# A change to a kernel

A Trainium2 kernel in raw Bass. Each change is traced through the code before it is run; then its result is given, and at the end why.

## The inputs

From the reference program:

~~~python
D_MODEL = 1024
BATCH = 1
SEQ = 1024
DEPTH = 2
DEC_BATCH = 8
DEC_SEQ = 8
PAST_LEN = 2048
PAGE_SIZE = 128
CONV_DIM = D_MODEL // 4
CONV_GROUPS = 4
CONV_W = 3
HG_WIDTH = D_MODEL // 4
HG_HEADS = 4
HG_DK = HG_WIDTH // HG_HEADS
HG_DV = HG_WIDTH // HG_HEADS
HG_CHUNK = 64
ATT_WIDTH = D_MODEL // 2
HEAD_DIM = 64
N_HEADS = ATT_WIDTH // HEAD_DIM
N_KV = 4
KV_WIDTH = N_KV * HEAD_DIM
IDX_HEADS = 8
IDX_DIM = 32
TOPK_MAX = 256
Q_BLOCK = 128
MIX_WIDTH = CONV_DIM + HG_WIDTH + ATT_WIDTH
N_MEM = 256
X_HEADS = 4
X_HEAD_DIM = 128
X_WIDTH = X_HEADS * X_HEAD_DIM
D_FF = 4 * D_MODEL
ROPE_THETA = 10000.0
LN_EPS = 1e-5
DN_ALPHA = (2 * DEPTH) ** 0.25
DN_BETA = (8 * DEPTH) ** -0.25
SPLIT_SIZES = (CONV_DIM, CONV_DIM, CONV_DIM, HG_WIDTH, HG_WIDTH, HG_WIDTH, HG_WIDTH,
               ATT_WIDTH, KV_WIDTH, KV_WIDTH, IDX_HEADS * IDX_DIM, IDX_DIM, IDX_HEADS)
SPLIT_POINTS = tuple(int(s) for s in np.cumsum(SPLIT_SIZES)[:-1])
N_IN = sum(SPLIT_SIZES)
F32 = jnp.float32
~~~

The reference program's inputs, by name, type and shape:

~~~text
x_prompt: float32 [1, 1024, 1024]
x_sample: float32 [8, 8, 1024]
cache_k: float32 [2, 160, 128, 4, 64]
cache_v: float32 [2, 160, 128, 4, 64]
cache_kidx: float32 [2, 160, 128, 32]
state_hgrn: float32 [2, 8, 4, 64, 64]
state_conv: float32 [2, 8, 2, 256]
cache_mem_k: float32 [2, 8, 256, 4, 128]
cache_mem_v: float32 [2, 8, 256, 4, 128]
page_table: int32 [8, 16]
mem_prompt: float32 [1, 256, 1024]
w_in: float32 [2, 1024, 3112]
w_conv: float32 [2, 3, 256]
hg_lb_logits: float32 [2, 256]
hg_norm: float32 [2, 256]
w_out: float32 [2, 1024, 1024]
ln1_g: float32 [2, 1024]
ln1_b: float32 [2, 1024]
w_xq: float32 [2, 1024, 512]
w_xk: float32 [2, 1024, 512]
w_xv: float32 [2, 1024, 512]
w_xo: float32 [2, 512, 1024]
ln2_g: float32 [2, 1024]
ln2_b: float32 [2, 1024]
w_up: float32 [2, 1024, 4096]
w_down: float32 [2, 4096, 1024]
ln3_g: float32 [2, 1024]
ln3_b: float32 [2, 1024]
~~~

## The kernel

This version passes the check below. Parts that the changes do not touch are left out, as marked.

~~~python
from contextlib import ExitStack, contextmanager
import concourse.bass as bass
from concourse import mybir
F32 = mybir.dt.float32
F32R = mybir.dt.float32r
BF16 = mybir.dt.bfloat16
U8 = mybir.dt.uint8
I32 = mybir.dt.int32
ALU = mybir.AluOpType
ACT = mybir.ActivationFunctionType
AX = mybir.AxisListType.X
P = 128
D = 1024
DEPTH = 2
SEQ = 1024
DB, DT = 8, 8
NS = DB * DT
TOK = SEQ + NS
NT = SEQ // P + 1
KC = D // P
# ... lines 21 to 26 left out
NMEM, XH, XD = 256, 4, 128
# ... lines 28 to 50 left out
OFF = {}
# ... lines 52 to 54 left out
    OFF[_name] = _n
    _n += _w
NARENA = _n
NHEAD = OFF["W"]
RR = OFF["S"]
class Chain:
    def __init__(self, eng, sem):
        self.eng, self.sem, self.n = eng, sem, 0
# ... lines 63 to 72 left out
def build(nc, i, o):
    ctx = ExitStack()
    with ctx:
        ctx.enter_context(nc.allow_non_contiguous_dma(reason="small parameter rows"))
        ar = ctx.enter_context(nc.sbuf_tensor("arena", [P, NHEAD], F32))
        cst = ctx.enter_context(nc.sbuf_tensor("cst", [P, NCST], F32))
        cst16 = ctx.enter_context(nc.sbuf_tensor("cst16", [P, NCST16], BF16))
        msk = ctx.enter_context(nc.sbuf_tensor("msk", [P, NMASK], U8))
        par = ctx.enter_context(nc.sbuf_tensor("par", [P, NPAR], F32))
        small = ctx.enter_context(nc.sbuf_tensor("small", [P, 192], F32))
        pages = ctx.enter_context(nc.sbuf_tensor("pages", [1, DB * NPG], I32))
        krow = ctx.enter_context(nc.sbuf_tensor("kidx_rows", [P, 2 * NPG + 1], I32))
        kvrow = ctx.enter_context(nc.sbuf_tensor("kv_rows", [P, DB * NPG], I32))
        ps = ctx.enter_context(nc.psum_tensor("ps", [P, 8 * 512], F32))
        sems, stacks, rest = [], [ctx], {}
        s_kit = ctx.enter_context(nc.semaphore("cached_kidx"))
        s_kvp = [ctx.enter_context(nc.semaphore(f"kv_gathered{n}")) for n in range(3)]
        def sem(name):
            s = stacks[-1].enter_context(nc.semaphore(name))
            sems.append(s)
            return s
        def at(region, off, *dims):
            n = 1
            for x in dims:
                n *= x
            base = (OFF[region] if isinstance(region, str) else region) + off
            if base < NHEAD:
                v = ar[:, base:base + n]
            else:
                v = rest["f32"][:, base - NHEAD:base - NHEAD + n]
            if len(dims) == 2:
                v = v.rearrange("p (a b) -> p a b", a=dims[0])
            if len(dims) == 3:
                v = v.rearrange("p (a b c) -> p a b c", a=dims[0], b=dims[1])
            if len(dims) == 4:
                v = v.rearrange("p (a b c d) -> p a b c d", a=dims[0], b=dims[1], c=dims[2])
            return v
        def cs(name):
            return cst[:, CST[name][0]:CST[name][1]]
        def bank(n, w=512):
            return ps[:, n * 512:n * 512 + w]
# ... lines 114 to 128 left out
        with nc.Block() as block:
            @block.sync
            def _(sp):
                sp.dma_start(cst[:, :], i["cst"]).then_inc(s_c, 16)
                sp.dma_start(at("A", 0, NCST16 + NMASK), i["cst_narrow"]).then_inc(s_cn, 16)
# ... lines 134 to 146 left out
            def _(dve):
# ... lines 148 to 151 left out
                dve.tensor_copy(cst16[:, :], at("A", 0, NCST16)).then_inc(s_cn, 1)
                dve.wait_ge(s_cn, 17)
                dve.tensor_copy(cst16[NS:P, 128 + TOK:], at("A", 0, NCST16)[0:NS, 128 + TOK:])
                dve.tensor_copy(msk[:, :], at("A", NCST16, NMASK))
# ... lines 156 to 176 left out
            def _(pool):
                pool.iota(krow[:, 2 * NPG:], [[0, 1]], base=0, channel_multiplier=1).then_inc(s_ki, 1)
# ... lines 179 to 183 left out
        def clear_all():
            with nc.Block() as block:
                @block.gpsimd
                def _(pool):
                    lo = min(s.num for s in sems)
                    hi = max(s.num for s in sems)
                    pool.sem_clear(range(lo, hi + 1))
        @contextmanager
        def own_semaphores():
            env["counts"] = {"dve": 0, "act": 0, "pool": 0}
            with ExitStack() as part:
                stacks.append(part)
                yield
                clear_all()
            del stacks[-1]
        env = dict(nc=nc, i=i, o=o, at=at, cs=cs, bank=bank, tcol=tcol, ps=ps, sem=sem, ident=ident, ident16=ident16,
                   start16=start16, spread=spread, causal=causal, own=own, lb_tab=lb_tab, lb=lb, oml=oml,
                   eps_t=eps_t, w_idx=w_idx, stat=stat, chd=chd, cha=cha, chp=chp, s_kit=s_kit, s_kvp=s_kvp, krow=krow[:, 0:2 * NPG], kvrow=kvrow, msk=msk, par=par, pages=pages)
        clear_all()
        with nc.Fori(0, DEPTH) as layer:
            env["layer"] = layer
            with nc.sbuf_tensor("arena_rest", [P, NARENA - NHEAD], F32) as rest["f32"]:
                with own_semaphores():
                    index_block(env)
                    mixer_block(env)
                    attend_block(env)
                with own_semaphores():
                    out_block(env)
                    cross_block(env)
            with (own_semaphores(), nc.sbuf_tensor("ffn_raw", [P, FFN_RAW], F32) as rest["f32"],
                  nc.sbuf_tensor("ffn_parts", [P, FFN_PARTS], F32R) as env["parts"]):
                ffn_block(env)
        s_yo = sem("y_out")
        with nc.Block() as block:
            @block.sync
            def _(sp):
                X = at("X", 0, NT, D)
                sp.dma_start(o["y_prompt"][0].rearrange("(t p) d -> p t d", p=P), X[:, 0:NT - 1, :]).then_inc(s_yo, 16)
                sp.dma_start(o["y_sample"].rearrange("b t d -> (b t) d"), X[0:NS, NT - 1, :]).then_inc(s_yo, 16)
# ... lines 223 to 232 left out
def topk(e, dve, ch):
    S, M = e["at"]("S", 0, SOFF + SW), e["at"]("M", 0, 2304 + SW)
# ... lines 235 to 288 left out
def lay(x, layer):
    return x[bass.ds(layer, 1)]
# ... lines 291 to 306 left out
def index_block(e):
    nc, i, o, at, bank, tcol, sem, layer = (e[k] for k in ("nc", "i", "o", "at", "bank", "tcol", "sem", "layer"))
    ident, w_idx, ps = e["ident"], e["w_idx"], e["ps"]
    X = at("X", 0, NT, D)
# ... lines 311 to 315 left out
    WD, WS = at("C", 3520, 512), at("C", 4032, 4, NS)
# ... lines 317 to 324 left out
    S = at("S", 0, SOFF + SW)
# ... lines 326 to 334 left out
    s_tp, s_ta, s_td = sem("xt_done"), sem("xt_copied_act"), sem("xt_copied_dve")
    s_zp, s_zi, s_ro, s_qp, s_qk = (sem(n) for n in ("zidx_done", "zidx_copied", "roped", "qk_turned", "qk_copied"))
    s_qb, s_qz = sem("sample_q_spread"), sem("sample_q_zeroed")
    s_wd, s_wt, s_ws = sem("sample_w_spread"), sem("sample_w_turned"), sem("sample_w_copied")
# ... lines 339 to 341 left out
    with nc.Block() as block:
        @block.sync
        def _(sp):
            sp.dma_start(wb, lay(i["w_in"], layer).rearrange("l (k p) n -> p (l k) n", p=P)[:, :, A_QI:NIN]
                         ).then_inc(s_w, 16)
            sp.dma_start(e["par"][:, :], lay(i["params"], layer).rearrange("l p n -> (l p) n")).then_inc(s_par, 16)
            sp.dma_start(o["y_prompt"][0].rearrange("(t p) d -> p t d", p=P), X[:, 0:NT - 1, :]).then_inc(s_xo, 16)
            sp.dma_start(o["y_sample"].rearrange("b t d -> (b t) d"), X[0:NS, NT - 1, :]).then_inc(s_xo, 16)
# ... lines 350 to 361 left out
        def _(pe):
            for t in range(NT):
                R = rows(t)
                for half in range(2):
# ... lines 366 to 371 left out
                    ins.then_inc(s_tp, 1)
            pe.wait_ge(s_w, 16)
            def turn(t):
# ... lines 375 to 380 left out
                ins.then_inc(s_qp, 1)
# ... lines 382 to 419 left out
            pe.wait_ge(s_wd, 1)
# ... lines 421 to 439 left out
            def sample_sum(n):
                a, g = n // 2, n % 2
                pe.wait_ge(s_zr, n + 1)
                for rr_ in range(2):
                    half = a // 2
# ... lines 445 to 455 left out
        def _(act):
            ch = chains(e, act, "act")
            for t in range(NT):
                act.wait_ge(s_tp, 2 * t + 1)
                act.copy(XT[:, 0:4, tcol(t)], bank((2 * t) % 4).rearrange("p (c n) -> p c n", c=4)[:, :, 0:rows(t)]
                         ).then_inc(s_ta, 1)
            def qk(t):
                act.wait_ge(s_qp, t + 1)
                act.copy(QKI[:, :, tcol(t)], bank(6 + t % 2, 384).rearrange("p (c n) -> p c n", c=3)[:, :, 0:rows(t)]
                         ).then_inc(s_qk, 1)
            def relu(n):
# ... lines 467 to 473 left out
                act.activation(r[0:R, n % 2, 0:4 * w].rearrange("p (h s) -> p h s", h=4),
                               ps[0:R, 2048 * set_of(n):2048 * set_of(n) + 2048].rearrange(
                                   "p (h s) -> p h s", h=4)[:, :, 0:w], ACT.Relu).then_inc(s_sr, 1)
            for t in range(NT):
# ... lines 478 to 482 left out
                act.copy(zi[0:R, t % 2, 0:288], bank(4 + t % 2, 296)[0:R, 0:288]).then_inc(s_zi, 1)
# ... lines 484 to 489 left out
            act.copy(WS.rearrange("p a s -> p (a s)"), bank(5, 4 * NS)).then_inc(s_ws, 1)
            for n in range(own_step, len(steps)):
                relu(n)
            for n in range(8):
# ... lines 494 to 496 left out
                act.activation(rs[:, n % 2, :], ps[:, 1024 * (n % 2):1024 * (n % 2) + 1024], ACT.Relu).then_inc(s_zr, 1)
            act.wait_ge(s_zd, 8)
            act.copy(S[:, SOFF:SOFF + HALF], ps[:, 2048:3072]).then_inc(s_ss, 1)
# ... lines 500 to 510 left out
        def _(dve):
            ch = chains(e, dve, "dve")
            for t in range(NT):
                dve.wait_ge(s_tp, 2 * t + 2)
# ... lines 515 to 548 left out
            for t in range(NT):
# ... lines 550 to 559 left out
                if t >= 2:
                    dve.wait_ge(s_qp, t - 1)
# ... lines 562 to 565 left out
                if t == NT - 1:
                    dve.tensor_tensor(WD[0:NS].rearrange("p (b h q) -> p b h q", b=DB, h=IH),
# ... lines 568 to 570 left out
                                      ALU.mult).then_inc(s_wd, 1)
# ... lines 572 to 581 left out
            dve.engine_nop().then_inc(s_qb, 1)
# ... lines 583 to 589 left out
SEG = [(0, 384), (384, 768), (768, TOK)]
# ... lines 591 to 596 left out
def mixer_block(e):
    nc, i, o, at, bank, tcol, sem, layer = (e[k] for k in ("nc", "i", "o", "at", "bank", "tcol", "sem", "layer"))
# ... lines 599 to 638 left out
    YT = at("A", 0, KC, TOK)
# ... lines 640 to 661 left out
    def diff(eng, ch, L, c):
# ... lines 663 to 672 left out
        eng.engine_nop().then_inc(s_D[c], 1)
# ... lines 674 to 682 left out
    with nc.Block() as block:
# ... lines 684 to 893 left out
        def _(act):
# ... lines 895 to 916 left out
            for n in range(2):
                for t in range(NT):
# ... lines 919 to 925 left out
                    else:
                        act.copy(zk[0:R, u % 2, :], bank(6 + u % 2)[0:R, :]).then_inc(s_ue, 1)
# ... lines 928 to 935 left out
            for t in range(NT):
                u, R = 2 * NT + t, rows(t)
                act.wait_ge(s_up, u + 1)
                act.copy(GI[0:R, t, :], bank(6 + u % 2, 256)[0:R, :]).then_inc(s_ue, 1)
# ... lines 940 to 957 left out
            def k_turned(t):
# ... lines 959 to 962 left out
                act.copy(KHT[0:R, t % 2, :], bank(4, 256)[0:R, :]).then_inc(s_ke, 1)
# ... lines 964 to 995 left out
        def _(pool):
# ... lines 997 to 1006 left out
            pool.engine_nop().then_inc(s_cu, 1)
            def rotate(n, t, w):
# ... lines 1009 to 1029 left out
                else:
# ... lines 1031 to 1043 left out
                    pool.engine_nop().then_inc(s_rot, 1)
# ... lines 1045 to 1065 left out
            pool.engine_nop().then_inc(s_cv, 1)
# ... lines 1067 to 1069 left out
            def mult(L):
# ... lines 1071 to 1078 left out
                pool.engine_nop().then_inc(s_G, 1)
# ... lines 1080 to 1085 left out
            pool.memset(at("W", 6016, 1536), 0.0).then_inc(s_hz, 1)
# ... lines 1087 to 1111 left out
        def _(dve):
# ... lines 1113 to 1120 left out
            dve.engine_nop().then_inc(s_tk, 1)
# ... lines 1122 to 1128 left out
            dve.engine_nop().then_inc(s_kk, 1)
# ... lines 1130 to 1134 left out
            dve.engine_nop().then_inc(s_b, 1)
# ... lines 1136 to 1144 left out
            dve.engine_nop().then_inc(s_kd, 1)
# ... lines 1146 to 1162 left out
            def state(t):
# ... lines 1164 to 1179 left out
                for c in range(2):
                    x = S0[:, :, c, :]
                    last = E0[:, c, SEQ:TOK].rearrange("p (b s) -> p b s", b=DB)[:, :, DT - 1:DT]
# ... lines 1183 to 1200 left out
            for k in range(len(work)):
# ... lines 1202 to 1212 left out
                if k == 2:
                    dve.wait_ge(s_e0, 1)
                    ch(dve.tensor_tensor(QT, GQ, E0, ALU.mult))
                    dve.engine_nop().then_inc(s_qs, 1)
# ... lines 1217 to 1230 left out
def attend_block(e):
    nc, i, o, at, bank, tcol, sem, layer = (e[k] for k in ("nc", "i", "o", "at", "bank", "tcol", "sem", "layer"))
    ident, ident16 = e["ident"], e["ident16"]
    qT, kT, V = at("X", 0, 4, TOK), at("X", 4 * TOK, 2, TOK), at("X", 6 * TOK, NT, 256)
    YT = at("A", 0, KC, TOK)
# ... lines 1236 to 1246 left out
    for n, (t, c) in enumerate(units):
        W = (t + 1) * P
# ... lines 1249 to 1273 left out
    def place_free(eng, b, half):
        if b >= 2:
            eng.wait_ge(s_zp, 2 * (b // 2 - 1) + half + 1)
    with nc.Block() as block:
# ... lines 1278 to 1300 left out
        def _(pe):
# ... lines 1302 to 1348 left out
            def sample_scores(bp):
                for k in range(5):
# ... lines 1351 to 1363 left out
                    for b2 in range(2):
                        for pair in range(2):
                            r0 = 32 * (2 * b2 + pair)
# ... lines 1367 to 1391 left out
            def sample_values(bp, g):
                turned_copied(5 * bp + g)
                for k in range(4 if g < 4 else 1):
                    j = 4 * g + k
                    for b2 in range(2):
                        for pair in range(2):
                            r0 = 32 * (2 * b2 + pair)
# ... lines 1399 to 1426 left out
        def _(act):
            def exp(n, hh):
                t, c = units[n]
                W = (t + 1) * P
                act.wait_ge(s_tt, 2 * (of_unit[n][-1] + 1))
                x = Pb[:, buf(n), hh, 0:W]
                last = len(of_unit[n]) - 1
                act.activation(x, x, ACT.Exp, bias=NM[:, buf(n), hh, last:last + 1], scale=-1.0,
                               accum_out=RS[:, buf(n), hh:hh + 1]).then_inc(s_ex, 1)
            def copy_turned(q):
# ... lines 1437 to 1440 left out
                act.copy(PT[:, q % 4, 0:len(tiles) * P], bank(4 + q % 2, len(tiles) * P)).then_inc(s_ga, 1)
            def copy_out(t):
                act.wait_ge(s_pv, groups_of[4 * t + 3][-1] + 1)
                act.copy(YT[:, 4:8, tcol(t)], bank(6 + t % 2).rearrange("p (c s) -> p c s", c=4)).then_inc(s_ye, 1)
# ... lines 1445 to 1472 left out
        def _(dve):
# ... lines 1474 to 1483 left out
            dve.engine_nop().then_inc(s_qa, 1)
# ... lines 1485 to 1498 left out
            def scale(n, hh):
                W = (units[n][0] + 1) * P
# ... lines 1501 to 1559 left out
class Norm:
    def __init__(self, e, name, X, lnt):
        self.e, self.X, self.g, self.b = e, X, lnt[:, 0:D], lnt[:, D:2 * D]
        sem = e["sem"]
# ... lines 1564 to 1568 left out
    def load(self, sp, n, layer):
        sp.dma_start(self.g, lay(self.e["i"]["ln"], layer)[:, n, :].broadcast_to([P, D])).then_inc(self.in_, 16)
        sp.dma_start(self.b, lay(self.e["i"]["ln"], layer)[:, n + 1, :].broadcast_to([P, D])).then_inc(self.in_, 16)
# ... lines 1572 to 1603 left out
    def unit_rows(self, ch, dve, t):
# ... lines 1605 to 1611 left out
        x = self.X[0:R, t, :]
        dve.tensor_scalar(x, x, self.mv[0:R, 4 * k:4 * k + 1], b, ALU.subtract, ALU.mult).then_inc(self.unit, 1)
    def pool(self, ch, pool, t):
        R = rows(t)
        x = self.X[0:R, t, :]
        if t == 0:
            pool.wait_ge(self.in_, 32)
        pool.wait_ge(self.unit, t + 1)
        ch(pool.tensor_tensor(x, x, self.g[0:R], ALU.mult))
        pool.tensor_tensor(x, x, self.b[0:R], ALU.add).then_inc(self.ready, 1)
XQW = 2048 + XH * TOK + 11776
def out_block(e):
    nc, i, o, at, bank, tcol, sem, layer = (e[k] for k in ("nc", "i", "o", "at", "bank", "tcol", "sem", "layer"))
    ident, ps = e["ident"], e["ps"]
    X, YT = at("X", 0, NT, D), at("A", 0, KC, TOK)
    WO = at("W", 0, KC, D)
    MV, MKT = at(RR, 0, 2, 512), at(RR, 1024, XH, NMEM)
    MK = at(RR, 2048, 2, 512)
    MT = at(RR, 3072, KC, NMEM)
# ... lines 1631 to 1637 stand in the diff
    with nc.Block() as block:
# ... lines 1639 to 1649 stand in the diff
            sp.dma_start(MT, i["memT"].rearrange("(k p) m -> p k m", p=P)).then_inc(s_m[0], 16)
            sp.dma_start(WK, w("w_xk")).then_inc(s_m[1], 16)
            sp.dma_start(WV, w("w_xv")).then_inc(s_m[2], 16)
            sp.dma_start(at(RR, XQW, KC, 512), w("w_xq")).then_inc(s_wq, 16)
            sp.wait_ge(s_me, 4)
            sp.dma_start(lay(o["mem_k"], layer).rearrange("l b (m p) d -> p (l b m) d", p=P), MK).then_inc(s_mo, 16)
            sp.dma_start(lay(o["mem_v"], layer).rearrange("l b (m p) d -> p (l b m) d", p=P), MV).then_inc(s_mo, 16)
            sp.wait_ge(s_mo, 32)
        @block.tensor
        def _(pe):
# ... lines 1660 to 1667 left out
            def turn(t):
                R = rows(t)
                pe.wait_ge(ln.ready, t + 1)
                if t:
                    pe.wait_ge(s_he, 2 * t)
                for half in range(2):
                    for c in range(4):
                        k = 4 * half + c
                        ins = pe.transpose(bank(4 + half)[:, c * P:c * P + R], X[0:R, t, k * P:(k + 1) * P],
                                           ident[0:R, 0:R])
                    ins.then_inc(s_ht, 1)
            for t in range(NT):
# ... lines 1680 to 1691 stand in the diff
            pe.wait_ge(s_m[0], 16)
            memory(0)
            memory(1)
            pe.wait_ge(s_oa, NT - 1)
# ... lines 1696 to 1705 left out
        def _(act):
            ch = chains(e, act, "act")
            act.preload_act_table_set("natural_log_exp_and_others")
            def memory(n):
                act.wait_ge(s_mp, n + 1)
                act.copy((MK, MV)[n // 2][:, n % 2, :], bank((6, 7, 2, 3)[n])).then_inc(s_me, 1)
            def hcopy(t):
                for half in range(2):
                    act.wait_ge(s_ht, 2 * t + half + 1)
                    act.copy(YT[:, 4 * half:4 * half + 4, tcol(t)],
                             bank(4 + half).rearrange("p (c s) -> p c s", c=4)[:, :, 0:rows(t)]).then_inc(s_he, 1)
# ... lines 1717 to 1738 left out
        def _(dve):
            ch = chains(e, dve, "dve")
            ch.mark(dve.tensor_scalar(e["kvrow"][:, :], e["kvrow"][:, :], float(NPHYS * P), None, ALU.add))
            dve.wait_ge(s_xi[0], 16)
            dve.wait_ge(s_xi[1], 16)
            for t in range(NT + 1):
# ... lines 1745 to 1752 left out
                if t:
                    ln.unit_rows(ch, dve, t - 1)
            keep(e, ch, "dve")
def cross_block(e):
    nc, i, o, at, bank, tcol, sem, layer = (e[k] for k in ("nc", "i", "o", "at", "bank", "tcol", "sem", "layer"))
    ident, ps = e["ident"], e["ps"]
    X, HT = at("X", 0, NT, D), at("A", 0, KC, TOK)
    WQ, WO = at(RR, XQW, KC, 512), at("W", 4096, 4, D)
    MV, MKT = at(RR, 0, 2, 512), at(RR, 1024, XH, NMEM)
    QX = at(RR, 2048, XH, TOK)
    r0 = 2048 + XH * TOK
    QM = at(RR, r0, DB, XH, NS)
    SK = [at(*x, XH, NMEM) for x in ((RR, r0 + 2048), (RR, r0 + 3072), ("W", 0), ("W", 1024))]
    SV = [at(*x, 2, 512) for x in ((RR, r0 + 4096), (RR, r0 + 5120), ("W", 2048), ("W", 3072))]
    Pb, PT = at(RR, r0 + 6144, 2, XH * NMEM), at(RR, r0 + 8192, 2 * XH, P)
# ... lines 1768 to 1774 stand in the diff
        "xs_done", "xs_batch", "xs_max", "xs_exp", "xp_scaled", "xp_turned", "xp_copied", "xo_done", "xo_copied",
        "xproj_done", "xproj_added", "h2_turned", "h2_copied"))
    s_gv, s_ge, s_gt, s_gc, s_l8 = (sem(n) for n in (
        "xo_rows_done", "xo_rows_copied", "xo_rows_turned", "xo_picked_dve", "ln2_sample_rows"))
    SV += [x.rearrange("p h m -> p (h m)").rearrange("p (a n) -> p a n", a=2) for x in SK]
    PB8 = at(RR, r0 + 8192, 2, DB, XH * DT)
    OG = Pb[:, 1, :].rearrange("p (g n) -> p g n", g=2)
    def pick(h):
        src = ps[:, 1024:2048].rearrange("p (g h j r q) -> p g h j r q", g=2, h=XH, j=4, r=XH)[:, :, h, :, h, :]
        return OT[:, h, 0:NS].rearrange("p (g j q) -> p g j q", g=2, j=4), src
    with nc.Block() as block:
        @block.sync
        def _(sp):
            sp.dma_start(WO, lay(i["w_xo"], layer).rearrange("l (k p) n -> p (l k) n", p=P)).then_inc(s_wo, 16)
            ln.load(sp, 2, layer)
            def keys_in(b):
                sp.dma_start(SK[b % 4], lay(i["mem_kT"], layer)[:, b].rearrange("l h d m -> d (l h) m")
                             ).then_inc(s_sk[b % 4], 16)
            def values_in(b):
                sp.dma_start(SV[b], lay(i["mem_v"], layer)[:, b].rearrange("l (a p) d -> p (l a) d", p=P)
                             ).then_inc(s_sv[b % 4], 16)
            for b in range(4):
                keys_in(b)
                values_in(b)
            for b in range(4, DB):
                sp.wait_ge(s_sb, b - 3)
                keys_in(b)
# ... lines 1802 to 1807 stand in the diff
            for c in range(XH):
                if c >= 2:
                    pe.wait_ge(s_qe, c - 1)
                for k in range(KC):
                    for n, (a, b) in enumerate(SEG):
                        ins = pe.matmul(bank(3 * (c % 2) + n, b - a), WQ[:, k, c * P:(c + 1) * P], HT[:, k, a:b],
                                        start=(k == 0), stop=(k == KC - 1))
                ins.then_inc(s_qp, 1)
            pe.wait_ge(s_qe, XH)
            def scores(t):
# ... lines 1818 to 1824 left out
                else:
                    pe.wait_ge(s_qm, 1)
                    for b in range(DB):
# ... lines 1828 to 1832 left out
                        ins.then_inc(s_sb, 1)
                ins.then_inc(s_sp, 1) if t < NT - 1 else None
            def turn(t):
                R = rows(t)
                if t < NT - 1:
                    pe.wait_ge(ln.ready, t + 1)
                else:
                    pe.wait_ge(s_l8, 1)
                for half in range(2):
                    if 2 * t + half >= 1:
                        pe.wait_ge(s_he, 2 * t + half)
# ... lines 1844 to 1847 left out
            def turn_p(t):
# ... lines 1849 to 1855 left out
                ins.then_inc(s_tp, 1)
            def values(t):
# ... lines 1858 to 1866 left out
                else:
                    pe.wait_ge(s_ex, NT)
                    for g in range(2):
# ... lines 1870 to 1877 left out
                        ins.then_inc(s_gv, 1)
# ... lines 1879 to 1883 left out
            def project(t):
# ... lines 1885 to 1890 left out
                if t == 0:
                    pe.wait_ge(s_wo, 16)
# ... lines 1893 to 1912 left out
        def _(act):
            ch = chains(e, act, "act")
            act.preload_act_table_set("natural_log_exp_and_others")
            for c in range(XH):
                act.wait_ge(s_qp, c + 1)
# ... lines 1918 to 1921 left out
            def exp(t):
                R, k = rows(t), t % 2
                act.wait_ge(s_mx, t + 1)
                if t >= 2:
                    act.wait_ge(s_tp, t - 1)
# ... lines 1927 to 1931 left out
            def hcopy(t):
                for half in range(2):
                    act.wait_ge(s_ht, 2 * t + half + 1)
# ... lines 1935 to 1937 left out
            for t in range(NT + 3):
                if t < NT:
# ... lines 1940 to 1942 left out
                    act.wait_ge(s_tp, t + 1)
                    if t:
                        act.wait_ge(s_pv, t)
                    if t < NT - 1:
                        act.copy(PT, ps[:, 1024:2048].rearrange("p (n s) -> p n s", n=8)).then_inc(s_te, 1)
# ... lines 1948 to 1958 left out
                    else:
                        for g in range(2):
                            act.wait_ge(s_gv, g + 1)
                            act.copy(OG[:, g, :], bank(g)).then_inc(s_ge, 1)
                        act.wait_ge(s_xp, t)
                        act.wait_ge(s_gt, 1)
                        for h in range(2):
                            act.copy(*pick(h)).then_inc(s_pe, 1)
# ... lines 1967 to 1972 left out
        def _(pool):
            ch = chains(e, pool, "pool")
            ch(pool.memset(at(RR, r0, DB * XH * NS), 0.0))
            pool.wait_ge(s_qe, XH)
# ... lines 1977 to 1980 left out
            pool.engine_nop().then_inc(s_qm, 1)
# ... lines 1982 to 1985 left out
        def _(dve):
            ch = chains(e, dve, "dve")
            def rowmax(t):
# ... lines 1989 to 1991 left out
                else:
                    dve.wait_ge(s_sb, DB)
# ... lines 1994 to 2006 left out
            for t in range(NT + 2):
# ... lines 2008 to 2015 left out
                if 1 <= t <= NT:
# ... lines 2017 to 2021 left out
                    ln.stats(ch, dve, t - 1)
                if t >= 2 and t != NT:
                    ln.unit_rows(ch, dve, t - 2)
            x = X[0:NS, NT - 1, :]
            dve.wait_ge(ln.in_, 32)
            dve.wait_ge(ln.unit, NT)
            ch(dve.tensor_tensor(x, x, ln.g[0:NS], ALU.mult))
            dve.tensor_tensor(x, x, ln.b[0:NS], ALU.add).then_inc(s_l8, 1)
            keep(e, ch, "dve")
FFC = 2
FFG = DFF // (FFC * P)
FFN_RAW = KC * FFC * P + TOK
FFN_PARTS = 2 * (KC * TOK + FFC * TOK + FFC * D + KC * P)
LN3_POOL = [0, 1, 2, 3, 4, 6]
def ffn_block(e):
    nc, i, o, at, bank, tcol, sem, layer = (e[k] for k in ("nc", "i", "o", "at", "bank", "tcol", "sem", "layer"))
    ps = e["ps"]
    X, HT = at("X", 0, NT, D), at("A", 0, KC, TOK)
    WU = [at(NHEAD, 0, KC, FFC * P), at("A", 0, KC, FFC * P)]
    WD = at("A", 2048, FFC, D)
    SQ = [at("A", 4096, TOK), at(NHEAD, 2048, TOK)]
    ln = Norm(e, "ln3", X, at("A", 4096 + TOK, 2 * D))
    parts, n = [], 0
    for c, w in ((KC, TOK), (FFC, TOK), (FFC, D), (KC, P)):
        parts.append([e["parts"][:, n + k * c * w:n + (k + 1) * c * w].rearrange("p (a b) -> p a b", a=c)
                      for k in range(2)])
# ... lines 2048 to 2055 stand in the diff
    with nc.Block() as block:
        @block.sync
        def _(sp):
            wu = lay(i["w_up"], layer).rearrange("l (k p) n -> p (l k) n", p=P)
            wd = lay(i["w_down"], layer).rearrange("l (k p) n -> p (l k) n", p=P)
            def up_in(g, n):
# ... lines 2062 to 2068 stand in the diff
            up_in(1, 1)
            with sp.Fori(0, FFG // 2 - 1) as g2:
                for n in range(2):
                    sp.wait_ge(s_uh, g2 * (4 * FFC) + (n + 1) * (2 * FFC))
                    sp.nop()
                    up_in(g2 * 2 + (n + 2), n)
                    sp.wait_ge(s_dl, g2 * (2 * FFC) + (n + 1) * FFC)
                    sp.nop()
                    down_in(g2 * 2 + (n + 1))
            sp.wait_ge(s_dl, (FFG - 1) * FFC)
            down_in(FFG - 1)
        @block.tensor
        def _(pe):
            with pe.Fori(0, FFG // 2) as g2:
                for n in range(2):
                    for c in range(FFC):
                        if c == 0:
                            pe.wait_ge(s_ad, g2 * (2 * NT) + (n * NT + AD0 - 1))
# ... lines 2087 to 2099 stand in the diff
                        R, b0 = rows(t), (6, 0)[t % 2]
                        for u, d in ((UH, DH), (UH, DL), (UL, DH)):
                            for a in range(2):
                                ins = pe.matmul(bank(b0 + a)[0:R, :], u[:, c, tcol(t)],
                                                d[:, c, 512 * a:512 * a + 512],
                                                start=(c == 0 and u is UH and d is DH),
                                                stop=(c == FFC - 1 and u is UL))
                        return ins
                    pe.wait_ge(s_ql, g2 * (6 * FFC) + (3 * (FFC * n + 1)))
                    pe.wait_ge(s_ad, g2 * (2 * NT) + (n * NT + AD0))
                    down(0, 0)
                    down(1, 0)
                    for t in range(NT):
                        if t % 3 == 0:
                            pe.wait_ge(s_ql, g2 * (6 * FFC) + (3 * (FFC * n + FFC - 1) + t // 3 + 1))
                        if t >= 2:
                            pe.wait_ge(s_ad, g2 * (2 * NT) + (n * NT + t - 1 + AD0))
                            down(t, 0)
                        down(t, 1).then_inc(s_dn, 1)
# ... lines 2119 to 2154 stand in the diff
                    ln.act(act, ch, t)
                if t:
                    ln.unit_act(act, t - 1)
            keep(e, ch, "act")
# ... lines 2159 to 2166 stand in the diff
                        pool.wait_ge(s_hi, g2 * (4 * FFC) + (2 * (FFC * n + c) + half + 1))
                        ks = slice(4 * half, 4 * half + 4)
                        pool.tensor_tensor(WL[:, ks, :], WU[n][:, ks, c * P:(c + 1) * P], WH[:, ks, :], ALU.subtract
                                           ).then_inc(s_uh, 1)
                    def down_low(c):
                        pool.wait_ge(s_dhi, g2 * (2 * FFC) + (FFC * n + c + 1))
                        pool.tensor_tensor(DL[:, c, :], WD[:, c, :], DH[:, c, :], ALU.subtract).then_inc(s_dl, 1)
# ... lines 2174 to 2178 left out
                    up_low(1, 1)
            for t in LN3_POOL:
                ln.pool(ch, pool, t)
            keep(e, ch, "pool")
# ... lines 2183 to 2196 stand in the diff
                ch.mark(dve.tensor_scalar(X[0:R, t, :], X[0:R, t, :], ALPHA, None, ALU.mult))
            ch.wait()
            def group(g2, n, last):
                dve.wait_ge(s_ad, g2 * (2 * NT) + (n * NT + AD0))
                for c in range(FFC):
                    def low(b):
                        x, y = SEG[b]
                        dve.wait_ge(s_qh, g2 * (6 * FFC) + (3 * (FFC * n + c) + b + 1))
                        dve.tensor_tensor(UL[:, c, x:y], SQ[c][:, x:y], UH[:, c, x:y], ALU.subtract
                                          ).then_inc(s_ql, 1)
                    for b, (x, y) in enumerate(SEG):
                        z = SQ[c][:, x:y]
                        dve.wait_ge(s_rl, g2 * (6 * FFC) + (3 * (FFC * n + c) + b + 1))
                        dve.tensor_tensor(z, z, z, ALU.mult).then_inc(s_sq, 1)
                        if b:
                            low(b - 1)
                    low(2)
                for t in range(NT):
                    R = rows(t)
                    dve.wait_ge(s_dn, g2 * (2 * NT) + (n * NT + t + 1 + DN0))
                    b0 = (6, 0)[t % 2] * 512
                    dve.tensor_tensor(X[0:R, t, :], X[0:R, t, :], ps[0:R, b0:b0 + 1024], ALU.add).then_inc(s_ad, 1)
                    if last:
                        dve.wait_ge(s_ad, (FFG - 1) * NT + t + 1 + AD0)
                        ln.stats(ch, dve, t)
                        if t:
                            ln.unit_shift(ch, dve, t - 1)
# ... lines 2224 to 2245 left out
    for n, half in ((64, 32), (32, 16)):
# ... lines 2247 to 2323 left out
~~~

## The check

Each version is built for the chip and then run in the instruction-level simulator with its race detector on. The run must end, and the outputs must be finite and agree with the reference within bounds. A version can fail by a data race, a semaphore race, a deadlock, NaN or inf, wrong values, a read of memory that it has not written, or a refusal by the build. The simulator fills memory that was never written with NaN and refuses most reads of bytes that still belong to an earlier tile. The race detector takes semaphore waits and drains, with what follows from them, as order. Queue order serves between TensorE's matmuls and transposes, except in the row-tile case below; on another engine it does not order a compute instruction's write after an earlier compute instruction's read, whatever the distance. It also counts as data races, when nothing orders them, two engines on one PSUM bank and 32-partition quadrant, reads included; two matmuls from different row tiles of one tiling mode into one bank and quadrant; and two Pool instructions in which different Q7 cores both read or both write the same 16 partitions, the cores being counted from each operand's start partition. A wait on an engine's compute instruction covers its earlier compute instructions. Most reads of SBUF or PSUM bytes last written under another tensor's name are refused, padding included.

## Change 1, to the kernel above

~~~diff
--- before.py
+++ after.py
@@ -1631,7 +1631,7 @@
     WK, WV = at(RR, 5120, KC, 512), at(RR, 9216, KC, 512)
     ln = Norm(e, "ln1", X, at(RR, 13312, 2 * D))
     s_m = [sem(f"mem_in{n}") for n in range(3)]
-    s_wo, s_xi = [sem(f"w_out{n}") for n in range(2)], [sem(f"x_back{n}") for n in range(2)]
+    s_wo, s_xi = [sem(f"w_out{n}") for n in range(6)], [sem(f"x_back{n}") for n in range(2)]
     s_mp, s_me, s_mt, s_mte, s_mo = (sem(n) for n in ("mem_done", "mem_copied", "mem_turned", "mem_turn_copied", "mem_out"))
     s_op, s_oa, s_ht, s_he = (sem(n) for n in ("out_done", "out_added", "h_turned", "h_copied"))
     s_wq = e["s_wq"] = sem("w_xq")
@@ -1639,11 +1639,12 @@
         @block.sync
         def _(sp):
             w = lambda n: lay(i[n], layer).rearrange("l (k p) n -> p (l k) n", p=P)
-            sp.dma_start(WO[:, 0:4, :], w("w_out")[:, 0:4, :]).then_inc(s_wo[0], 16)
+            for k in range(4):
+                sp.dma_start(WO[:, k:k + 1, :], w("w_out")[:, k:k + 1, :]).then_inc(s_wo[k], 16)
             heads = lay(i["w_out"], layer)[:, 512:].rearrange("l (c h g d) n -> h g d (l c) n", c=2, h=2, g=2)
-            for h in range(2):
-                for g in range(2):
-                    sp.dma_start(WO[64 * h:64 * h + 64, 4 + g:8:2, :], heads[h, g]).then_inc(s_wo[1], 16)
+            for g in range(2):
+                for h in range(2):
+                    sp.dma_start(WO[64 * h:64 * h + 64, 4 + g:8:2, :], heads[h, g]).then_inc(s_wo[4 + g], 16)
             sp.dma_start(X[:, 0:NT - 1, :], o["y_prompt"][0].rearrange("(t p) d -> p t d", p=P)).then_inc(s_xi[0], 16)
             sp.dma_start(X[0:NS, NT - 1, :], o["y_sample"].rearrange("b t d -> (b t) d")).then_inc(s_xi[1], 16)
             ln.load(sp, 0, layer)
@@ -1680,12 +1681,14 @@
                 R = rows(t)
                 if t >= 2:
                     pe.wait_ge(s_oa, t - 1)
-                for k in range(KC):
-                    if t == 0 and k % 4 == 0:
-                        pe.wait_ge(s_wo[k // 4], (16, 64)[k // 4])
+                for n, k in enumerate((0, 1, 2, 3, 4, 6, 5, 7)):
+                    if t == 0 and k < 4:
+                        pe.wait_ge(s_wo[k], 16)
+                    elif t == 0:
+                        pe.wait_ge(s_wo[4 + k % 2], 32)
                     for a in range(2):
                         ins = pe.matmul(bank(2 * (t % 2) + a)[0:R, :], YT[:, k, tcol(t)], WO[:, k, 512 * a:512 * a + 512],
-                                        start=(k == 0), stop=(k == KC - 1))
+                                        start=(n == 0), stop=(n == KC - 1))
                 ins.then_inc(s_op, 1)
                 if t >= 2:
                     turn(t - 2)
@@ -1768,7 +1771,7 @@
     OT = at(RR, r0 + 9216, XH, P)
     ln = Norm(e, "ln2", X, at(RR, r0 + 9728, 2 * D))
     NM, RS, RI = e["stat"][:, 0:8], e["stat"][:, 8:16], e["stat"][:, 16:24]
-    s_wq, s_wo = e["s_wq"], sem("w_xo")
+    s_wq, s_wo, s_wf = e["s_wq"], sem("w_xo"), sem("w_up_first")
     s_sk, s_sv = [sem(f"mem_keys{n}") for n in range(4)], [sem(f"mem_values{n}") for n in range(4)]
     s_qp, s_qe, s_qm = (sem(n) for n in ("xq_done", "xq_copied", "xq_masked"))
     s_sp, s_sb, s_mx, s_ex, s_pn, s_tp, s_te, s_pv, s_pe, s_xp, s_xa, s_ht, s_he = (sem(n) for n in (
@@ -1802,6 +1805,11 @@
             sp.wait_ge(s_sb, DB)
             for b in range(4, DB):
                 values_in(b)
+            sp.wait_ge(s_gv, 2)
+            sp.dma_start(at("W", 0, KC, FFC * P),
+                         lay(i["w_up"], layer).rearrange("l (k p) n -> p (l k) n", p=P)[:, :, 0:FFC * P]
+                         ).then_inc(s_wf, 16)
+            sp.wait_ge(s_wf, 16)
         @block.tensor
         def _(pe):
             pe.wait_ge(s_wq, 16)
@@ -2048,8 +2056,8 @@
         n += 2 * c * w
     (HH, HL), (UH, UL), (DH, DL), (WH, WL) = parts
     s_wu, s_wd = [sem(f"w_up{n}") for n in range(2)], sem("w_down")
-    s_th, s_tp, s_tl, s_hi, s_uh, s_dhi, s_dl = (sem(n) for n in (
-        "h_high", "h_high_pool", "h_low", "w_up_high", "w_up_low", "w_down_high", "w_down_low"))
+    s_th, s_tl, s_hi, s_uh, s_dhi, s_dl = (sem(n) for n in (
+        "h_high", "h_low", "w_up_high", "w_up_low", "w_down_high", "w_down_low"))
     s_ub, s_rl, s_sq, s_qh, s_ql, s_dn, s_ad = (sem(n) for n in (
         "up_halves", "up_relu", "u_squared", "u_high", "u_low", "down_done", "down_added"))
     UB0, DN0, AD0 = 2, 1, 2
@@ -2062,7 +2070,6 @@
                 sp.dma_start(WU[n], wu[:, :, bass.ds(g * (FFC * P), FFC * P)]).then_inc(s_wu[n], 16)
             def down_in(g):
                 sp.dma_start(WD, wd[:, bass.ds(g * FFC, FFC), :]).then_inc(s_wd, 16)
-            up_in(0, 0)
             sp.wait_ge(s_tl, KC)
             down_in(0)
             ln.load(sp, 4, layer)
@@ -2087,13 +2094,15 @@
                         for half in range(2):
                             pe.wait_ge(s_uh, g2 * (4 * FFC) + (2 * (FFC * n + c) + half + 1))
                             if n == 0 and c == 0:
-                                pe.wait_ge(s_tl, 4 * (half + 1))
-                            for k in range(4 * half, 4 * half + 4):
-                                for w, h in ((WH, HH), (WH, HL), (WL, HH)):
+                                pe.wait_ge(s_th, 4 + 4 * half)
+                            for w, h in ((WH, HH), (WL, HH), (WH, HL)):
+                                if n == 0 and c == 0 and h is HL:
+                                    pe.wait_ge(s_tl, 4 * (half + 1))
+                                for k in range(4 * half, 4 * half + 4):
                                     for b, (x, y) in enumerate(SEG):
                                         ins = pe.matmul(bank(3 * c + b, y - x), w[:, k, :], h[:, k, x:y],
                                                         start=(k == 0 and h is HH and w is WH),
-                                                        stop=(k == KC - 1 and w is WL))
+                                                        stop=(k == KC - 1 and h is HL))
                             ins.then_inc(s_ub, 1)
                     pe.wait_ge(s_dl, g2 * (2 * FFC) + (n + 1) * FFC)
                     def down(t, c):
@@ -2119,36 +2128,44 @@
         @block.scalar
         def _(act):
             ch = chains(e, act, "act")
-            for k in range(KC - 2):
+            def up_high(g2, n, c, half):
+                act.wait_ge(s_ub, g2 * (4 * FFC) + (2 * (FFC * n + c) + half - 1 + UB0))
+                ks = slice(4 * half, 4 * half + 4)
+                act.copy(WH[:, ks, :], WU[n][:, ks, c * P:(c + 1) * P]).then_inc(s_hi, 1)
+            def first_high(g2, n):
+                act.wait_ge(s_wu[n], g2 * 16 + 16)
+                up_high(g2, n, 0, 0)
+                up_high(g2, n, 0, 1)
+            def group(g2, n, last):
+                def down_high(c):
+                    act.copy(DH[:, c, :], WD[:, c, :]).then_inc(s_dhi, 1)
+                act.wait_ge(s_wd, g2 * 32 + 16 * (n + 1))
+                act.wait_ge(s_dn, g2 * (2 * NT) + (n * NT + DN0))
+                down_high(0)
+                up_high(g2, n, 1, 0)
+                down_high(1)
+                up_high(g2, n, 1, 1)
+                for c in range(FFC):
+                    def square_high(b):
+                        x, y = SEG[b]
+                        act.wait_ge(s_sq, g2 * (6 * FFC) + (3 * (FFC * n + c) + b + 1))
+                        act.copy(UH[:, c, x:y], SQ[c][:, x:y]).then_inc(s_qh, 1)
+                    act.wait_ge(s_ub, g2 * (4 * FFC) + (2 * (FFC * n + c) + 2 + UB0))
+                    for b, (x, y) in enumerate(SEG):
+                        act.activation(SQ[c][:, x:y], bank(3 * c + b, y - x), ACT.Relu).then_inc(s_rl, 1)
+                        if b:
+                            square_high(b - 1)
+                    square_high(2)
+                if not last:
+                    first_high(g2 + n, 1 - n)
+            first_high(0, 0)
+            for k in range(KC):
                 act.copy(HH[:, k, :], HT[:, k, :]).then_inc(s_th, 1)
-            with act.Fori(0, FFG // 2) as g2:
+            with act.Fori(0, FFG // 2 - 1) as g2:
                 for n in range(2):
-                    def up_high(c, half):
-                        act.wait_ge(s_ub, g2 * (4 * FFC) + (2 * (FFC * n + c) + half - 1 + UB0))
-                        ks = slice(4 * half, 4 * half + 4)
-                        act.copy(WH[:, ks, :], WU[n][:, ks, c * P:(c + 1) * P]).then_inc(s_hi, 1)
-                    def down_high(c):
-                        act.copy(DH[:, c, :], WD[:, c, :]).then_inc(s_dhi, 1)
-                    act.wait_ge(s_wu[n], g2 * 16 + 16)
-                    up_high(0, 0)
-                    up_high(0, 1)
-                    act.wait_ge(s_wd, g2 * 32 + 16 * (n + 1))
-                    act.wait_ge(s_dn, g2 * (2 * NT) + (n * NT + DN0))
-                    down_high(0)
-                    up_high(1, 0)
-                    down_high(1)
-                    up_high(1, 1)
-                    for c in range(FFC):
-                        def square_high(b):
-                            x, y = SEG[b]
-                            act.wait_ge(s_sq, g2 * (6 * FFC) + (3 * (FFC * n + c) + b + 1))
-                            act.copy(UH[:, c, x:y], SQ[c][:, x:y]).then_inc(s_qh, 1)
-                        act.wait_ge(s_ub, g2 * (4 * FFC) + (2 * (FFC * n + c) + 2 + UB0))
-                        for b, (x, y) in enumerate(SEG):
-                            act.activation(SQ[c][:, x:y], bank(3 * c + b, y - x), ACT.Relu).then_inc(s_rl, 1)
-                            if b:
-                                square_high(b - 1)
-                        square_high(2)
+                    group(g2, n, False)
+            group(FFG // 2 - 1, 0, False)
+            group(FFG // 2 - 1, 1, True)
             act.preload_act_table_set("natural_log_exp_and_others")
             for t in range(NT + 1):
                 if t < NT:
@@ -2159,8 +2176,6 @@
         @block.gpsimd
         def _(pool):
             ch = chains(e, pool, "pool")
-            for k in range(KC - 2, KC):
-                pool.tensor_copy(HH[:, k, :], HT[:, k, :]).then_inc(s_tp, 1)
             with pool.Fori(0, FFG // 2) as g2:
                 for n in range(2):
                     def up_low(c, half):
@@ -2183,14 +2198,12 @@
         @block.vector
         def _(dve):
             ch = chains(e, dve, "dve")
+            dve.engine_nop().then_inc(s_wu[0], 16)
             dve.engine_nop().then_inc(s_ub, UB0)
             dve.engine_nop().then_inc(s_dn, DN0)
             dve.engine_nop().then_inc(s_ad, AD0)
             for k in range(KC):
-                if k < KC - 2:
-                    dve.wait_ge(s_th, k + 1)
-                else:
-                    dve.wait_ge(s_tp, k - KC + 3)
+                dve.wait_ge(s_th, k + 1)
                 dve.tensor_tensor(HL[:, k, :], HT[:, k, :], HH[:, k, :], ALU.subtract).then_inc(s_tl, 1)
             for t in range(NT):
                 R = rows(t)
~~~

### Trace

1. The hunks, in order.
 - out_block semaphores: `s_wo` grows from 2 to 6.
 - out_block sync: the first half of `w_out` becomes four DMAs on `s_wo[0..3]`; the four `heads` DMAs run g-outer on `s_wo[4 + g]`.
 - out_block tensor: k order is 0,1,2,3,4,6,5,7, with new waits, and start/stop follow n.
 - cross_block semaphores: new `s_wf`.
 - cross_block sync: after `s_gv` 2, a DMA of the first `w_up` slice into `at("W", 0, KC, FFC * P)`, then a wait.
 - ffn semaphores: `s_tp` goes.
 - ffn sync: `up_in(0, 0)` goes.
 - ffn tensor: products are reordered to WH·HH, WL·HH, WH·HL, with waits on `s_th` and `s_tl`.
 - ffn scalar: high parts are hoisted into `first_high`, all eight `HH` copies are here, and the last trip is peeled.
 - ffn Pool: the `HH` copies go.
 - ffn vector: a nop adds 16 to `s_wu[0]`; the wait becomes `s_th` k+1.

2. out_block weights. Do the waits cover each chunk? For k = 0..3, chunk k has one DMA on `s_wo[k]`, wait 16. For g = 0 the destination `4 + g:8:2` is chunks 4 and 6, with two DMAs (h = 0, 1) on `s_wo[4]`, wait 32. For g = 1 it is chunks 5 and 7 on `s_wo[5]`, wait 32. `4 + k % 2` gives 4 for k = 4, 6 and 5 for k = 5, 7. Each wait takes the full total of its semaphore, as the Trainium skill's DMA page requires (only the full increment means landed). The partition halves 0–63 and 64–127 are both covered by h. Closed.

3. out_block accumulation. n = 0 is k = 0 with start; n = 7 is k = 7 with stop. Banks `2 * (t % 2) + a` are unchanged, and every chunk is added once. Closed by `start=(n == 0), stop=(n == KC - 1)`.

4. cross_block's new DMA: who still uses W 0..2047? `SK[2]`, `SK[3]` lie at W 0 and W 1024, 1024 words each. `SV += [x.rearrange... for x in SK]` makes `SV[6]`, `SV[7]` the same bytes. `SV[2]`, `SV[3]` are at W 2048 and 3072, and WO at 4096, outside the destination. Matmuls are the readers. The scores end with `s_sb`; the sample values end per g with `ins.then_inc(s_gv, 1)`, so `s_gv` 2 follows both groups, and it is the tensor queue's increment, covering the earlier score reads. The body of the sample values is partly left out, but the activation engine itself copies both banks on `s_gv` g+1 = 1 and 2, so 2 means both groups are finished. The earlier `values_in` writes must have landed before those matmuls read them. No race shows.

5. Can the added waits block? The sync queue has nothing after them in that block, and `s_gv` needs only DMAs already issued (keys, values, WO, ln, and `w_xq` from out_block). `s_wf` reaches 16 from one DMA. `FFC` is a module global, defined before the call. Closed.

6. `s_wu[0]` counts. The nop gives 16; `up_in(2, 0)` gives 32, `up_in(4, 0)` 48. `first_high(0, 0)` waits 0·16 + 16 = 16. `group(g2, 1)` calls `first_high(g2 + 1, 0)`, waiting 32 at g2 = 0. The last is `first_high(7, 0)` at g2 = 6, wait 128 = 16 + 7·16, and the sync loop has FFG // 2 − 1 = 7 trips. `s_wu[1]`: `up_in(1, 1)` gives 16, used by `first_high(0, 1)`; at g2 = 7 the wait is 128 = 16 + 7·16. Can another increment meet the first wait? `up_in(2, 0)` waits for `s_uh` 4, which needs `s_hi`, which needs the first wait to have passed. Counts close.

7. ffn scalar ordering. `first_high(0, 0)` waits `s_ub` 0 − 1 + 2 = 1 and 2, given by the nop `UB0 = 2`. The Pool's `up_low` then follows `s_hi` 1 and 2. `group(0, 0)` waits `s_wd` 16. That needs `down_in(0)` after `s_tl` 8, which needs eight `s_th`, all issued before the group. At g2 = 6, n = 1 the hoisted call waits for `s_ub` 57 = 7·8 + 1; through group 13 there are 14·4 = 56 half-increments plus 2 = 58. No cycle. The peeled `group(7, 0, False)` ends in `first_high(7, 1)`, and `group(7, 1, True)` adds nothing further.

8. ffn tensor. Half 0 waits `s_uh` 1 and `s_th` 4, covering WH, WL and `HH[0..3]`; before HL it waits `s_tl` 4. Half 1 takes 8 and 8. Start falls on k = 0 of WH·HH in half 0, once per bank. Stop falls on k = 7 of WH·HL, the last product of half 1. The same three products are summed. Closed.

9. HT's bytes. `WU[1]` and `WD` overlie HT in region A. Their DMAs wait `s_tl` 8; the vector's eight subtractions each waited for `s_th` k+1, so the scalar reads of HT are finished too. The removed Pool copies leave no reader of `s_tp` in the printed ffn lines. Closed.

10. Who writes `WU[0]` before its first read, and under what name? `WU = [at(NHEAD, 0, KC, FFC * P), ...]`. In `at`, base = NHEAD, so `if base < NHEAD` fails and the view is `rest["f32"][:, 0:2048]`. At ffn_block that entry is the tensor `"ffn_raw"`, opened by `nc.sbuf_tensor("ffn_raw", [P, FFN_RAW], F32) as rest["f32"]`.

11. The new DMA runs in cross_block, inside `with nc.sbuf_tensor("arena_rest", ...) as rest["f32"]`. `NHEAD = OFF["W"]`, so `at("W", 0, ...)` has base NHEAD and is `"arena_rest"[:, 0:2048]`. That tensor is closed before ffn_raw opens. The offsets agree and probably the addresses do too, which is the hand-over the change counts on. The name does not agree.

12. Does anything rewrite `ffn_raw[:, 0:2048]` first? The only printed writer is `up_in(g, 0)`. The removed call was g = 0; the remaining first one is `up_in(2, 0)`, after `s_uh` 4. The vector nop on `s_wu[0]` moves no bytes. `SQ[1]` starts at 2048, outside. So `act.copy(WH[:, ks, :], WU[n][:, ks, c * P:(c + 1) * P])` in `first_high(0, 0)` reads bytes last written under `arena_rest`. The check refuses most reads of bytes last written under another tensor's name. Were the addresses different, the bytes would not hold this tensor's data either.

13. Weighing. The reordered weights, counts and accumulations hold on the printed lines. The read of `WU[0]` by the first activation copy of ffn_block in layer 0 is refused on every schedule, and the printed lines show no earlier fault. The forecast is a refused read of another tensor's bytes.

Verdict before the run: it reads memory that it has not written, or goes out of bounds (chance of passing: 4 in 100).

### Result

The version read memory that it had not written, or went out of bounds.

~~~text
RuntimeError: Attempt to read data for sbuf tensor ffn_raw (id: 16) accessed memory that's potentially conflicting with
  - arena_rest (line 205, 
~~~

## Why change 1 failed

Another version passed the same check. Against the failing version (the hunks that bear on the fault; 3 others are left out):

~~~diff
--- before.py
+++ after.py
@@ -84,7 +84,7 @@
         krow = ctx.enter_context(nc.sbuf_tensor("kidx_rows", [P, 2 * NPG + 1], I32))
         kvrow = ctx.enter_context(nc.sbuf_tensor("kv_rows", [P, DB * NPG], I32))
         ps = ctx.enter_context(nc.psum_tensor("ps", [P, 8 * 512], F32))
-        sems, stacks, rest = [], [ctx], {}
+        sems, stacks, rest = [], [ctx], {"g": ctx.enter_context(nc.sbuf_tensor("arena_g", [P, NT * 256], F32))}
         s_kit = ctx.enter_context(nc.semaphore("cached_kidx"))
         s_kvp = [ctx.enter_context(nc.semaphore(f"kv_gathered{n}")) for n in range(3)]
         def sem(name):
@@ -98,6 +98,8 @@
             base = (OFF[region] if isinstance(region, str) else region) + off
             if base < NHEAD:
                 v = ar[:, base:base + n]
+            elif base >= OFF["G"]:
+                v = rest["g"][:, base - OFF["G"]:base - OFF["G"] + n]
             else:
                 v = rest["f32"][:, base - NHEAD:base - NHEAD + n]
             if len(dims) == 2:
@@ -202,7 +204,7 @@
         clear_all()
         with nc.Fori(0, DEPTH) as layer:
             env["layer"] = layer
-            with nc.sbuf_tensor("arena_rest", [P, NARENA - NHEAD], F32) as rest["f32"]:
+            with nc.sbuf_tensor("arena_rest", [P, OFF["G"] - NHEAD], F32) as rest["f32"]:
                 with own_semaphores():
                     index_block(env)
                     mixer_block(env)
@@ -1802,11 +1804,11 @@
             for b in range(4, DB):
                 sp.wait_ge(s_sb, b - 3)
                 keys_in(b)
-            sp.wait_ge(s_sb, DB)
+            sp.wait_ge(s_qp, XH)
             for b in range(4, DB):
                 values_in(b)
-            sp.wait_ge(s_gv, 2)
-            sp.dma_start(at("W", 0, KC, FFC * P),
+            sp.wait_ge(s_sb, DB)
+            sp.dma_start(at("G", 0, KC, FFC * P),
                          lay(i["w_up"], layer).rearrange("l (k p) n -> p (l k) n", p=P)[:, :, 0:FFC * P]
                          ).then_inc(s_wf, 16)
             sp.wait_ge(s_wf, 16)
@@ -2038,16 +2040,16 @@
             keep(e, ch, "dve")
 FFC = 2
 FFG = DFF // (FFC * P)
-FFN_RAW = KC * FFC * P + TOK
+FFN_RAW = TOK
 FFN_PARTS = 2 * (KC * TOK + FFC * TOK + FFC * D + KC * P)
 LN3_POOL = [0, 1, 2, 3, 4, 6]
 def ffn_block(e):
     nc, i, o, at, bank, tcol, sem, layer = (e[k] for k in ("nc", "i", "o", "at", "bank", "tcol", "sem", "layer"))
     ps = e["ps"]
     X, HT = at("X", 0, NT, D), at("A", 0, KC, TOK)
-    WU = [at(NHEAD, 0, KC, FFC * P), at("A", 0, KC, FFC * P)]
+    WU = [at("G", 0, KC, FFC * P), at("A", 0, KC, FFC * P)]
     WD = at("A", 2048, FFC, D)
-    SQ = [at("A", 4096, TOK), at(NHEAD, 2048, TOK)]
+    SQ = [at("A", 4096, TOK), at(NHEAD, 0, TOK)]
     ln = Norm(e, "ln3", X, at("A", 4096 + TOK, 2 * D))
     parts, n = [], 0
     for c, w in ((KC, TOK), (FFC, TOK), (FFC, D), (KC, P)):
~~~

The change removes `up_in(0, 0)` and lets cross_block load the first `w_up` slice with `sp.dma_start(at("W", 0, KC, FFC * P), ...)`. Since `NHEAD = OFF["W"]`, that view is words 0 to 2047 of `arena_rest`. That tensor's `with` then closes, `ffn_raw` opens, and `WU[0] = at(NHEAD, 0, KC, FFC * P)` is words 0 to 2047 of `ffn_raw`. Nothing writes these under the new name first: the vector engine's nop on `s_wu[0]` only counts, and `up_in(2, 0)` waits for `s_uh`. So `first_high(0, 0)` likely makes the refused read; the message names the two tensors, not the instruction. The deciding rule is the check's: most reads of SBUF or PSUM bytes last written under another tensor's name are refused.

The repair cures it. Hunk 1 opens `arena_g` for the whole kernel, hunks 2 and 3 route `G` to it and out of `arena_rest`, the fourth printed hunk loads the slice there, and the fifth reads `WU[0]` there. Writer and reader now share one tensor that stays open until the kernel ends.

Whether a chip would be harmed is unclear (not run). If both tensors start at the same address, which no printed line gives, the bytes are the right weights, landed behind `sp.wait_ge(s_wf, 16)`, and only the checker objects.

The passing kernel was protected by `up_in(0, 0)`, which wrote under `ffn_raw`.

The trace in hindsight. Steps 10 to 12 decided it: `base < NHEAD` fails for both views, so the name changes from `arena_rest` to `ffn_raw` between write and read. Recounts hold: 128 = 16 + 7·16 on each `s_wu`, and 57 = 7·8 + 1 against 56 + 2 on `s_ub`.

Step 11's "probably the addresses do too" was a guess; the message confirms a conflict with `arena_rest`, not equal starts. Step 4 rested partly on the left-out body of the sample values.

The trace named no second fault. The failing run does not settle the new weight waits, product order or hoisted copies; the printed hunks of the other version leave those lines alone, so its pass supports them as far as the three hunks left out do the same.

To carry over. When a load is moved ahead of the scope that opens its reader's tensor, resolve both views to tensor names, not just offsets. A semaphore bump that stands in for the removed load supplies the count but writes no bytes.
